# A change to a kernel

A Trainium2 kernel in Tile. Each change is traced through the code before it is run; then its result is given, and at the end why.

## The inputs

From the reference program:

~~~python
D_MODEL = 1024
BATCH = 1
SEQ = 1024
DEPTH = 2
D_INNER = 2 * D_MODEL
D_MLSTM = D_INNER // 2
D_RET = D_INNER - D_MLSTM
N_HEADS_MLSTM = 4
N_HEADS_RET = 4
HD_M = D_MLSTM // N_HEADS_MLSTM
HD_R = D_RET // N_HEADS_RET
CONV_K = 4
CHUNK = 64
EPS = 1e-6
ROPE_BASE = 10000.0
D_IN_PROJ = 5 * D_MLSTM + 2 * N_HEADS_MLSTM + 4 * D_RET
kernel_name = 'hybrid_mlstm_retention_parallel_heads'
_drawn_inputs = setup_inputs
def setup_inputs(seed: int = 0) -> dict:
    key = jax.random.key(seed)
    ks = jax.random.split(key, 16)
    f32 = jnp.float32
    x = jax.random.normal(ks[0], (BATCH, SEQ, D_MODEL), f32)
    c = jax.random.normal(ks[1], (BATCH, D_MODEL), f32)
    offset = jax.random.randint(ks[2], (BATCH, 1), 0, 4096, dtype=jnp.int32)
    positions = offset + jnp.arange(SEQ, dtype=jnp.int32)[None, :]
    w_ada = jax.random.normal(ks[3], (DEPTH, D_MODEL, 3 * D_MODEL), f32) * (0.5 * D_MODEL ** -0.5)
    b_ada = jax.random.normal(ks[4], (DEPTH, 3 * D_MODEL), f32) * 0.02
    norm_g = 1.0 + 0.02 * jax.random.normal(ks[5], (DEPTH, D_MODEL), f32)
    w_in = jax.random.normal(ks[6], (DEPTH, D_MODEL, D_IN_PROJ), f32) * (D_MODEL ** -0.5)
    conv_w = jax.random.normal(ks[7], (DEPTH, CONV_K, 2 * D_MLSTM), f32) * (CONV_K ** -0.5)
    conv_b = jax.random.normal(ks[8], (DEPTH, 2 * D_MLSTM), f32) * 0.02
    b_igate = jax.random.normal(ks[9], (DEPTH, N_HEADS_MLSTM), f32) * 0.1
    b_fgate = (jnp.linspace(3.0, 6.0, N_HEADS_MLSTM, dtype=f32)[None, :]
               + 0.1 * jax.random.normal(ks[10], (DEPTH, N_HEADS_MLSTM), f32))
    gn_m = 1.0 + 0.02 * jax.random.normal(ks[11], (DEPTH, D_MLSTM), f32)
    gn_r = 1.0 + 0.02 * jax.random.normal(ks[12], (DEPTH, D_RET), f32)
    w_out = jax.random.normal(ks[13], (DEPTH, D_INNER, D_MODEL), f32) * (D_INNER ** -0.5)
    final_g = 1.0 + 0.02 * jax.random.normal(ks[14], (D_MODEL,), f32)
    return {'x': x, 'c': c, 'positions': positions, 'w_ada': w_ada, 'b_ada': b_ada,
            'norm_g': norm_g, 'w_in': w_in, 'conv_w': conv_w, 'conv_b': conv_b,
            'b_igate': b_igate, 'b_fgate': b_fgate, 'gn_m': gn_m, 'gn_r': gn_r,
            'w_out': w_out, 'final_g': final_g}
def setup_inputs(seed=0):
    import zlib
    import numpy as np
    out = dict(_drawn_inputs(seed))
    spreads = {}
    factors = {'norm_g': 6.316,
     'conv_b': 64.0,
     'b_igate': 200.0,
     'gn_m': 22.254,
     'gn_r': 8.0,
     'final_g': 24.489}
    for name, (base, spread) in spreads.items():
        noise = np.random.default_rng([zlib.crc32(name.encode()), seed]).standard_normal(out[name].shape)
        drawn = base * np.exp(spread * noise) if base else spread * noise
        out[name] = __import__('jax').numpy.asarray(drawn.astype(out[name].dtype))
    for name, factor in factors.items():
        out[name] = (out[name] * factor).astype(out[name].dtype)
    return out
~~~

## The kernel

This version passes the check below. Parts that the changes do not touch are left out, as marked.

~~~python
import math
from contextlib import ExitStack
import numpy as np
import concourse.bass as bass
import concourse.tile as tile
from concourse import mybir
from concourse.masks import make_identity
from concourse._compat import with_exitstack
F32 = mybir.dt.float32
F32R = mybir.dt.float32r
I32 = mybir.dt.int32
AF = mybir.ActivationFunctionType
ALU = mybir.AluOpType
PSUM = bass.MemoryType.PSUM
DRAM = bass.MemoryType.DRAM
P = 128
D = 1024
T = 1024
DEPTH = 2
HD = 256
NH = 4
KT = D // P
HALF = 512
CH = 256
NCH = T // CH
EPS = 1e-6
OFF_MQ, OFF_MK, OFF_MV, OFF_MO, OFF_MZ, OFF_I = 0, 1024, 2048, 3072, 4096, 5120
OFF_RQ, OFF_RK, OFF_RV, OFF_RZ = 5128, 6152, 7176, 8200
MAG_Q = 1.5 * 2.0 ** 17
MAG_I = 1.5 * 2.0 ** 23
BIG = 1e30
NB = 59
NACC = 12
NW = 5
NR = 12
WHOLE = (0, 3)
def place(t):
    return t % 2 if t // 2 in WHOLE else 0
def span(j):
    return CH if j in WHOLE else P
GAMMA = [1.0 - 2.0 ** (-5.0 - h) for h in range(NH)]
C_FREQ = 0
C_GS = 1
C_EPS = 9
C_KS = 17
N_CONST = 29
def shape_constants():
    c = np.zeros((P, N_CONST), np.float32)
    step = np.arange(128, dtype=np.float32) * (np.float32(1.0) / np.float32(127.0))
    c[:, C_FREQ] = np.float32(1.0) / (10000.0 ** step.astype(np.float64)).astype(np.float32)
    p = np.arange(P, dtype=np.float64)
    for h in range(NH):
        for tt in range(2):
            c[:, C_GS + 2 * h + tt] = GAMMA[h] ** (-(p + 128 * tt))
            c[:, C_EPS + 2 * h + tt] = EPS * 256.0 * GAMMA[h] ** (-2.0 * (p + 128 * tt))
            c[:, C_KS + 3 * h + tt] = GAMMA[h] ** (CH - p - 128 * tt)
        c[:, C_KS + 3 * h + 2] = GAMMA[h] ** (P - p)
    return c
def two_pi_split():
    c = 1.0 / (2.0 * math.pi)
    def top(v):
        m, e = math.frexp(v)
        return math.ldexp(round(m * 4096.0) / 4096.0, e)
    c1 = top(c)
    c2 = top(c - c1)
    return c1, c2, float(np.float32(c - c1 - c2))
@with_exitstack
def tile_hybrid_trunk(ctx, tc, x, xt, c, positions, w_ada, b_ada, norm_g, w_in, w_blk, w_val, conv_w, conv_b,
                      b_igate, b_fgate, gn_m, gn_r, w_out, final_g, consts, out):
    nc = tc.nc
    V, A, G, PE, Q = nc.vector, nc.scalar, nc.gpsimd, nc.tensor, nc.sync
    x = x[0]
    out = out[0]
    cst = ctx.enter_context(tc.tile_pool(name="cst", bufs=1))
    big = ctx.enter_context(tc.tile_pool(name="big", bufs=NB))
    wrk = ctx.enter_context(tc.tile_pool(name="wrk", bufs=2))
    dpool = ctx.enter_context(tc.tile_pool(name="dram", bufs=1, space=DRAM))
    pp = ctx.enter_context(tc.tile_pool(name="pp", bufs=4, space=PSUM))
    pa = ctx.enter_context(tc.tile_pool(name="pa", bufs=4, space=PSUM))
    uid = [0]
    def nm(s):
        uid[0] += 1
        return f"{s}_{uid[0]}"
    def bt(dt=F32, n=512):
        return big.tile([P, n], dt, tag="b", name=nm("b"))
    def wt(tag, n, bufs, dt=F32):
        t = wrk.tile([P, 516 if tag == "acc" else n], dt, tag=tag, bufs=bufs, name=nm(tag))
        return t[:, 0:n] if tag == "acc" else t
    def ps_a():
        return pa.tile([P, 512], F32, tag="a", name=nm("pa"))
    def ps_x():
        return pp.tile([P, 512], F32, tag="x", bufs=2, name=nm("px"))
    def ps_z():
        return pp.tile([P, 512], F32, tag="z", bufs=2, name=nm("pz"))
    turn = [0]
    def ps_p():
        turn[0] ^= 1
        return ps_x() if turn[0] else ps_z()
    def f(ap):
        return ap.bitcast(F32)
    planned = [False]
    def late(ins):
        if planned[0]:
            tc.keep_in_program_order(ins)
        return ins
    class Later:
        def __getattr__(self, name):
            call = getattr(nc.vector, name)
            return lambda *a, **k: late(call(*a, **k))
    clock = [0]
    pending = []
    def launch(gen, delay=0, last=0):
        uid[0] += 1
        pending.append([clock[0] + delay, uid[0] + last * 1000000, gen])
    def tick():
        clock[0] += 1
        while True:
            due = [p for p in pending if p[0] <= clock[0]]
            if not due:
                return
            p = min(due, key=lambda q: (q[0], q[1]))
            try:
                p[0] = clock[0] + next(p[2])
            except StopIteration:
                pending.remove(p)
    def begin(gen):
        launch(gen, next(gen), 1)
    def drain():
        while pending:
            tick()
    def run_units(gen):
        for _ in gen:
            tick()
    def mm3(o, lt, rt, start, stop, more=False):
        PE.matmul(o, lt[0], rt[0], start=start, stop=False, skip_group_check=more)
        PE.matmul(o, lt[0], rt[1], start=False, stop=False, skip_group_check=more)
        PE.matmul(o, lt[1], rt[0], start=False, stop=stop, skip_group_check=more)
    ident = cst.tile([P, P], F32, tag="ident", name="ident")
    make_identity(nc, ident)
    ones = cst.tile([P, 1], F32, tag="ones", name="ones")
    V.memset(ones, 1.0)
    mhalf = cst.tile([P, 4], F32, tag="mhalf", name="mhalf")
    V.memset(mhalf, -0.5)
    rmask = cst.tile([P, 384], F32, tag="rmask", name="rmask")
    V.memset(rmask, 1.0)
    ones_r = cst.tile([P, P], F32R, tag="ones_r", name="ones_r")
# ... lines 147 to 149 left out
    kc = cst.tile([P, N_CONST], F32, tag="kc", name="kc")
    Q.dma_start(kc, consts)
    xdr = [dpool.tile([D, HALF], F32, name=f"xdr{i}") for i in range(2)]
    ndr = [[[dpool.tile([8, 32, HALF], F32, name=f"ndr{l}_{h}_{i}") for i in range(2)] for h in range(8)]
           for l in range(DEPTH)]
    gdr = [[[[dpool.tile([P, HALF], F32, name=f"gdr{l}_{h}_{m}_{i}") for i in range(2)] for m in range(2)]
            for h in range(8)] for l in range(DEPTH)]
    kdr = [[[dpool.tile([HD, HALF], F32, name=f"kdr{l}_{h}_{i}") for i in range(2)] for h in range(8)]
           for l in range(DEPTH)]
    qdr, kfr = ([[[dpool.tile([HD, HALF], F32, name=f"{n}{l}_{h}_{i}") for i in range(2)] for h in range(8)]
                 for l in range(DEPTH)] for n in ("qdr", "kfr"))
    vdr = [[[dpool.tile([2 * CH, HD], F32, name=f"vdr{l}_{h}_{j}") for j in range(NCH)] for h in range(8)]
           for l in range(DEPTH)]
    gbd = [dpool.tile([P, HALF], F32, name=f"gbd{i}") for i in range(2)]
    mdr = [dpool.tile([NH, T], F32, name=f"mdr{l}") for l in range(DEPTH)]
    ring = [cst.tile([P, 4 * 258], F32R, tag=f"ring{i}", name=f"ring{i}") for i in range(2)]
# ... lines 166 to 168 left out
    gsh = [cst.tile([P, 2, KT], F32, tag=f"gsh{l}", name=f"gsh{l}") for l in range(DEPTH)]
    def load_ada_rows(l):
        rows = wt("rows", P, 2)
        Q.dma_start(rows[0:8, :], norm_g[l].rearrange("(r c) -> r c", c=P))
        Q.dma_start(rows[8:32, :], b_ada[l].rearrange("(r c) -> r c", c=P))
        return rows
    def load_head_rows(l):
        rows = wt("rows", P, 2)
        Q.dma_start(rows[0:16, :], conv_b[l].rearrange("(r c) -> r c", c=P))
        Q.dma_start(rows[16:80, :], conv_w[l].rearrange("t (r c) -> (t r) c", c=P))
        Q.dma_start(rows[80:88, :], gn_m[l].rearrange("(r c) -> r c", c=P))
        Q.dma_start(rows[88:96, :], gn_r[l].rearrange("(r c) -> r c", c=P))
        bg = cst.tile([P, 1], F32, tag=f"bg{l}", name=f"bg{l}")
        Q.dma_start(bg[0:4, :], b_fgate[l].unsqueeze(1))
        Q.dma_start(bg[32:36, :], b_igate[l].unsqueeze(1))
        return rows, bg
    def ada_cols(l, rows):
        cl = cst.tile([P, P], F32, tag=f"cols{l}", name=f"cols{l}")
        bg = None
        pt = ps_a()
        PE.transpose(pt[:, 0:32], rows[0:32, :], ident[0:32, 0:32])
        V.tensor_copy(cl[:, 0:8], pt[:, 0:8])
        V.tensor_copy(cl[:, 104:128], pt[:, 8:32])
        cols[l] = (cl, bg)
# ... lines 193 to 205 left out
    def gn_col(l, h, ct):
        return cols[l][0][:, 88 + 2 * h + ct:89 + 2 * h + ct]
    cact = cst.tile([P, KT], F32, tag="cact", name="cact")
    cth = cst.tile([P, KT], F32, tag="cth", name="cth")
    def load_cact(crow):
        pt = ps_a()
        PE.transpose(pt[:, 0:8], crow[0:8, :], ident[0:8, 0:8])
        A.activation(cth, pt[:, 0:8], AF.Tanh, scale=0.5)
        V.scalar_tensor_tensor(cact, cth, 1.0, pt[:, 0:8], ALU.add, ALU.mult)
        V.tensor_scalar(cact, cact, 0.5, None, ALU.mult)
    def finish_gsh(l, k, n, psh, psc):
        cl = cols[l][0]
        V.tensor_tensor(gsh[l][:, 1, k:k + n], psh, cl[:, 104 + k:104 + k + n], ALU.add)
        t1 = wt("sm1", 4, 2)[:, 0:n]
        V.scalar_tensor_tensor(t1, psc, 1.0, cl[:, 112 + k:112 + k + n], ALU.add, ALU.add)
        V.tensor_tensor(gsh[l][:, 0, k:k + n], t1, cl[:, k:k + n], ALU.mult)
    def ada_load(l, g):
        raws = []
        for kk in range(KT):
            raw = bt()
            Q.dma_start(raw.rearrange("p (w c) -> p w c", w=2),
                        w_ada[l, kk * P:(kk + 1) * P].rearrange("p (w c) -> p w c", c=D)[:, 0:2, g * 256:(g + 1) * 256])
            raws.append(raw)
        return raws
    def ada_group(raws, acc, kks):
        for kk in kks:
            if kk == 0:
                V.tensor_scalar(acc, raws[0], cact[:, 0:1], None, ALU.mult)
            else:
                V.scalar_tensor_tensor(acc, raws[kk], cact[:, kk:kk + 1], acc, ALU.mult, ALU.add)
    def ada_sums(l, g, acc, pt):
        for which in range(2):
            for i in range(2):
                PE.matmul(pt[:, 4 * g + 2 * which + i:4 * g + 2 * which + i + 1],
                          acc[:, which * 256 + i * P:which * 256 + (i + 1) * P], ones, start=True, stop=True)
    def ada_rows(l, c0, accs):
        acc = wt("acc", 512, NACC)
        accs.append(acc)
        for k in range(KT):
            raw = wt("acc", 512, NACC)
            Q.dma_start(raw, w_ada[l, k * P:(k + 1) * P, c0:c0 + 512])
            yield 2
            if k == 0:
                late(V.tensor_scalar(acc, raw, cact[:, 0:1], None, ALU.mult))
            else:
                late(V.scalar_tensor_tensor(acc, raw, cact[:, k:k + 1], acc, ALU.mult, ALU.add))
    def ada_columns_later(l):
        cl = cols[l][0]
        for half in range(2):
# ... lines 255 to 270 left out
        for half in range(2):
# ... lines 272 to 290 left out
    def adaptive(l, gcol, gb):
        if l + 1 < DEPTH:
            yield from ada_columns_later(l + 1)
            yield from gate_cols(l, gcol)
        else:
            yield from gate_rows(l)
    def gate_cols(l, gcol):
        for half in range(2):
            accs = []
            yield from ada_rows(l, 2 * D + half * 512, accs)
            yield 2
            pt = ps_a()
            for i in range(4):
                PE.matmul(pt[:, i:i + 1], accs[0][:, i * P:(i + 1) * P], ones, start=True, stop=True)
            V.tensor_tensor(gcol[:, 4 * half:4 * half + 4], pt[:, 0:4],
                            cols[l][0][:, 120 + 4 * half:124 + 4 * half], ALU.add)
            yield 1
    def norm_scale(xt, sst, ccs=(0, 1), act_rows=(), rows=range(4)):
        for tt in rows:
            for cc in ccs:
                if tt in act_rows:
                    A.activation(xt[tt][cc], xt[tt][cc], AF.Copy, scale=sst[tt])
                else:
                    V.tensor_scalar(xt[tt][cc], xt[tt][cc], sst[tt], None, ALU.mult)
    def norm_transpose(xt, k):
        pt = ps_a()
        for tt in range(4):
            PE.transpose(pt[:, tt * P:(tt + 1) * P], xt[tt][k // 4][:, (k % 4) * P:(k % 4 + 1) * P], ident)
        return pt
    def norm_evac(l, pt, k, on_act=False):
        hf = wt("acc", 512, NACC)
        if on_act:
            A.activation(hf, pt, AF.Identity, scale=gsh[l][:, 0, k:k + 1], bias=gsh[l][:, 1, k:k + 1])
        else:
            V.tensor_scalar(hf, pt, gsh[l][:, 0, k:k + 1], gsh[l][:, 1, k:k + 1], ALU.mult, ALU.add)
        return hf
    def w_block(l, c0, p):
        return w_blk[l, (c0 - 8 * (c0 > OFF_I)) // P, p]
    def ring_load(src):
        r = wt("R", 512, NR)
        Q.dma_start(r, src)
        return r
    def high(r, h=None):
        h = wt("wH", 512, NW, F32R) if h is None else h
        A.copy(h, r)
        return h
    def low(h, r, eng=G):
        lo = wt("R", 512, NR, F32R)
        eng.tensor_tensor(lo, r, f(h), ALU.subtract)
        return lo
    def split_w(r, eng=G, h=None):
        h = high(r, h)
        return tiles4(h, low(h, r, eng))
    def tiles4(h, r):
        return [(h[:, a * P:(a + 1) * P], r[:, a * P:(a + 1) * P]) for a in range(4)]
    def load_w(l, c0):
        res = []
        for r in [ring_load(w_block(l, c0, p)) for p in range(2)]:
            res += split_w(r)
        return res
    def half_block(pt, w, hT, half, k0, k1):
        for k in range(k0, k1):
            mm3(pt, w[k], hT[k][half], k == 0, k == KT - 1)
    def proj_units(w, hT, evac):
        for half in range(2):
            pt = ps_p()
            for k0 in (0, 4):
                half_block(pt, w, hT, half, k0, k0 + 4)
                if k0:
                    evac(half, pt)
                yield
    rdr = [[dpool.tile([P, HALF], F32, name=f"rdr{i}{j}") for i in range(2)] for j in range(2)]
    def rotary_tables():
        V = Later()
# ... lines 365 to 368 left out
        for n in range(4):
# ... lines 370 to 389 left out
            parts = ((1, 0.0, tmp), (0, 0.25, a1))
            for which, sh, dst in parts:
                if sh:
                    V.tensor_scalar(turn, turn, sh, None, ALU.add)
# ... lines 394 to 396 left out
                V.tensor_scalar(dst, dst, 0.49999994, -0.49999994, ALU.min, ALU.max)
            for which, sh, dst in parts:
                Q.dma_start(rdr[which][i][:, cs], dst)
            yield 1
    def gate_raw(l):
        gr = wt("wgr", KT * 8, 1)
        Q.dma_start(gr.rearrange("p (k g) -> p k g", k=KT),
                    w_in[l, :, OFF_I:OFF_I + 8].rearrange("(k p) g -> p k g", p=P))
        return gr
    def gate_weights(gr):
        wg = (wt("cH", 516, 1, F32R)[:, 0:KT * 36], wt("cL", 516, 1, F32R)[:, 0:KT * 36])
        gr3 = gr.rearrange("p (k g) -> p k g", k=KT)
        w3 = [w.rearrange("p (k g) -> p k g", k=KT) for w in wg]
        for w in w3:
            late(A.activation(w[:, :, 4:32], ones.unsqueeze(1).to_broadcast([P, KT, 28]), AF.Copy, scale=0.0))
        for a, b in ((0, 4), (32, 0)):
            late(A.copy(w3[0][:, :, a:a + 4], gr3[:, :, b:b + 4]))
            late(V.tensor_tensor(w3[1][:, :, a:a + 4], gr3[:, :, b:b + 4], f(w3[0][:, :, a:a + 4]), ALU.subtract))
        return wg
    def gate_units(wg, hT, pgs):
        for half in range(2):
            pg = ps_a()
            for k in range(KT):
                mm3(pg[0:36, :], [w[:, k * 36:(k + 1) * 36] for w in wg], hT[k][half], k == 0, k == KT - 1)
            pgs.append(pg)
            yield
    def gate_chain(l, pgs, gt):
        V = Later()
        bg = cols[l][1]
        COL = wt("COL", 8 * 16, 1)
# ... lines 427 to 431 left out
        for half in range(2):
# ... lines 433 to 442 left out
        for half in range(2):
# ... lines 444 to 446 left out
        for half in range(2):
# ... lines 448 to 451 left out
            V.tensor_tensor(lf[0:4], lf[0:4], lfq[0:4], ALU.subtract)
            bq, br = e, wt("zt", 512, 1) if half else wt("n", 512, 1)
            yield 1
            V.tensor_tensor_scan(bq[0:4], on4[0:4], lfq[0:4], prev.get("bq", 0.0), ALU.mult, ALU.add)
# ... lines 456 to 477 left out
        for half in range(2):
# ... lines 479 to 484 left out
        ME = wt("ME", 32, 1)
# ... lines 486 to 508 left out
        V.tensor_tensor(we, we, eul4[:, :, 0:6, 0], ALU.mult)
        gt.update(C4=C4, eul4=eul4, em3=em3, wi=wi, we=we, dc=dc)
    def gate_z(src, g, sign=1.0):
        th = wt("acc", 512, NACC)
        A.activation(th, src, AF.Tanh, scale=0.5 * sign)
        V.scalar_tensor_tensor(g, th, 1.0, src, ALU.add, ALU.mult)
    def gate_o(src, g, store, sign=1.0):
        th = wt("acc", 512, NACC)
        A.activation(th, src, AF.Tanh, scale=0.5 * sign)
        V.scalar_tensor_tensor(g, th, 1.0, g, ALU.add, ALU.mult)
        late(Q.dma_start(store, g))
    def z_evac(res, m):
        def evac(half, pz):
            res[m][half] = wt("acc", 512, NACC)
            gate_z(pz, res[m][half])
        return evac
    def o_evac(res, m, store):
        def evac(half, po):
            gate_o(po, res[m][half], store[m][half])
        return evac
    def zcol(hg, m):
        return (OFF_MZ if hg < 4 else OFF_RZ) + (hg % 4) * HD + m * P
    def ocol(hg, m):
        return OFF_MO + hg * HD + m * P
# ... lines 533 to 535 left out
        def whole(pair):
            t = wt("acc", 512, NACC)
            V.tensor_tensor(t, f(pair[0]), f(pair[1]), ALU.add)
            return t
        def keep(name, t):
            pair = (bt(F32R), bt(F32R))
            split_to(pair, t)
            F[name].append(pair)
# ... lines 544 to 559 left out
    POOL_LOW = ("S1", "S3", "a22")
    PRODUCT = {"a11": ("X", "11"), "S1": ("Z", "U1"), "S2": ("X", "U2"), "a12": ("Y", "21"), "S4": ("Z", "22"),
               "S3": ("X", "U3"), "a22": ("X", "U4")}
    VNAMES = ("a12", "a11", "S2", "S1", "S3", "a22", "S4")
    def slot_order(kinds):
        slots, held = [], []
        for j, kind in enumerate(kinds):
            if kind == "v":
                slots += [(j, n, part) for n in VNAMES for part in range(2)]
                continue
            follow = j + 1 < len(kinds) and kinds[j + 1] != "v"
            slots += [(j, "a11", 0), (j, "S1", 0)] + held + [(j, "S2", 0), (j, "a12", 0)]
            slots += [(j, n, 0) for n in (("S4", "S3") if follow else ("S3", "S4", "a22"))]
            held = [(j, "a22", 0)] if follow else []
        return slots
    class Feeder:
        def __init__(self, now, jobs, slots):
            self.events, self.forms, self.now = [], {}, now
            at = [{} for _ in jobs]
            for t, (j, n, part) in enumerate(slots):
                at[j].setdefault(n, t)
            for j, add in enumerate(jobs):
                add(self, j, at[j])
            self.events.sort(key=lambda e: e[0])
            self.run()
        def run(self):
            while self.events and self.events[0][0] <= self.now:
                self.events.pop(0)[1]()
        def step(self):
            self.now += 1
            self.run()
        def take(self, j, n):
            return self.forms.pop((j, n))()
        def quad(self, blk, at, u):
            raw, r, h = {}, {}, {}
            a11, a12, a21, a22 = blk[0][0], blk[0][1], blk[1][0], blk[1][1]
            def ev(t, fn, *args):
                self.events.append((t, lambda: fn(*args)))
            def load(n, src):
                raw[n] = ring_load(src)
            def add(n, src):
                G.dma_start(raw[n], src, accum_op=ALU.add)
            def total(n, one, two):
                raw[n] = raw[one]
                V.tensor_tensor(raw[n], raw[one], raw[two], ALU.add)
            def hi(n):
                h[n] = high(raw[n])
            def lo(n, eng):
                r[n] = low(h[n], raw[n], eng)
# ... lines 609 to 628 left out
    def pair_forms(l, cols2):
        def add(feed, j, at):
            blk = [[w_block(l, c, kh) for kh in range(2)] for c in cols2]
            r, h = feed.quad(blk, at, 1)
            feed.forms.update({(j, n): lambda n=n: tiles4(h[n], r[n]) for n in at})
        return add
    def vpair_forms(l, heads):
        def add(feed, j, at):
            got = [feed.quad([[w_val[l, h, kh * 2 + kp] for kh in range(2)] for h in heads], at, 2)
                   for kp in range(2)]
            feed.forms.update({(j, n): lambda n=n: [(h[n][:, a * HD:(a + 1) * HD], r[n][:, a * HD:(a + 1) * HD])
                                                    for r, h in got for a in range(2)] for n in at})
        return add
    def pair_product(F, done, loose=False, conv=False):
        bank, keep, full = {}, {}, {}
        def halo(n, pt):
            if conv:
                V.tensor_copy(full[n][:, 0:3], pt[:, HALF - 3:HALF])
        def product(n, part, w):
# ... lines 648 to 653 left out
            with tc.high_priority():
# ... lines 655 to 658 left out
                elif n == "a12":
                    c = keep["a11"] if loose else bank["Y"]
                    V.tensor_tensor(c, bank["Y"], keep["a11"], ALU.add)
                    halo("S2", c)
                    done(0, 0, c)
                elif n == "S3":
                    V.tensor_tensor(keep["S1"], bank["X"], keep["S1"], ALU.add)
                    done(1, 1, full["S1"] if conv else keep["S1"])
                elif n == "S4":
                    V.tensor_tensor(keep["S2"], bank["Z"], keep["S2"], ALU.add)
                    done(0, 1, full["S2"] if conv else keep["S2"])
                else:
                    halo("S1", bank["X"])
                    done(1, 0, bank["X"])
        return product
    def vpair_product(l, F, heads):
        banks, keeps = [{}, {}], [{}, {}]
        def store(part, i, half, src):
            vH, vL = (wt("acc", 512, NACC, F32R) for _ in range(2))
            A.activation(vH, src, AF.Copy, scale=-1.0 if i else 1.0)
            yield 1
            if i:
                V.scalar_tensor_tensor(vL, src, -1.0, f(vH), ALU.mult, ALU.subtract)
            else:
                V.tensor_tensor(vL, src, f(vH), ALU.subtract)
            yield 1
            dst = vdr[l][heads[i]][half * 2 + part].rearrange("(i t p) c -> i p t c", i=2, p=P)
            for o, v in zip(dst, (vH, vL)):
                late(Q.dma_start(o, f(v).rearrange("p (t c) -> p t c", t=2)))
        def product(n, part, w):
            b, form = PRODUCT[n]
# ... lines 690 to 701 left out
            with tc.high_priority():
                if n == "a11":
                    c = wt("acc", 512, NACC)
                    A.copy(c, bank["X"])
                    V.tensor_tensor(c, bank["Y"], c, ALU.add)
                    launch(store(part, 0, 0, c))
                elif n in ("S1", "S2"):
                    keep[n] = wt("acc", 512, NACC)
                    A.copy(keep[n], bank[b])
                elif n == "S3":
                    V.tensor_tensor(keep["S1"], bank["X"], keep["S1"], ALU.add)
                    launch(store(part, 1, 1, keep["S1"]))
                elif n == "S4":
                    V.tensor_tensor(keep["S2"], bank["Z"], keep["S2"], ALU.add)
                    launch(store(part, 0, 1, keep["S2"]))
                else:
                    launch(store(part, 1, 0, bank["X"]))
        return product
    def z_gate(src, g, sign, store=None):
        th = wt("acc", 512, NACC)
        A.activation(th, src, AF.Tanh, scale=0.5 * sign)
        yield 1
        V.scalar_tensor_tensor(g, th, 1.0, src, ALU.add, ALU.mult)
        if store is not None:
            yield 1
            late(Q.dma_start(store, g))
    def o_gate(src, g, store, sign, wait=0):
        th = wt("acc", 512, NACC)
        A.activation(th, src, AF.Tanh, scale=0.5 * sign)
        yield 1 + wait
        V.scalar_tensor_tensor(g, th, 1.0, g, ALU.add, ALU.mult)
        yield 1
        late(Q.dma_start(store, g))
    def z_done(store):
        def done(m, half, src):
            launch(z_gate(src, wt("acc", 512, NACC), -1.0 if m else 1.0, store[m][half]))
        return done
    def zo_done(store):
        g, got = {}, {}
        def done(o, half, src):
            got[o, half] = src
            if not o:
                g[half] = wt("acc", 512, NACC)
                launch(z_gate(src, g[half], 1.0))
            if (1 - o, half) in got:
                launch(o_gate(got[1, half], g[half], store[half], -1.0, 1 - o))
        return done
    def split_to(dst, src, eng=G):
        A.copy(dst[0], src)
        eng.tensor_tensor(dst[1], src, f(dst[0]), ALU.subtract)
    def conv_chain(l, hg, which, m, half, pt):
        cl = cols[l][0]
        ct = which * 8 + hg * 2 + m
        acc = wt("acc", 512, NACC)
        o = 3 * half
        A.activation(acc, pt[:, o:o + HALF], AF.Identity, bias=cl[:, 8 + ct:9 + ct], scale=cl[:, 72 + ct:73 + ct])
        yield 1
        for d in range(1, 4):
            wcol = cl[:, 24 + 16 * (3 - d) + ct:25 + 16 * (3 - d) + ct]
            e = 0 if half else d
            V.scalar_tensor_tensor(acc[:, e:], pt[:, o + e - d:o + HALF - d], wcol, acc[:, e:], ALU.mult, ALU.add)
        yield 1
        th = wt("acc", 512, NACC)
        A.activation(th, acc, AF.Tanh, scale=0.5)
        yield 1
        V.scalar_tensor_tensor(acc, th, 1.0, acc, ALU.add, ALU.mult)
        yield 1
        spill(acc, l, hg, which, m, half)
    def k_store(src, l, hg, m, half):
        zt = wt("acc", 512, NACC)
        n = HALF - half * CH
        a = n // P
        V.transpose(zt[:, 0:n].rearrange("p (b a c) -> p a b c", a=a, c=32),
                    src[:, 0:n].rearrange("p (a b c) -> p a b c", a=a, c=32))
        late(Q.dma_start(kdr[l][hg][half][m * P:(m + 1) * P, 0:n], zt[:, 0:n]))
    def k_load(l, hg, j):
        half = j // 2
        a = 2 if half else 4
        kr = wt("acc", 512, NACC)
        src = kdr[l][hg][half].rearrange("(b i) t -> i b t", i=32)
        for tb in range(4):
            o = tb * a * 32 + (j % 2) * 64
            Q.dma_start(kr[tb * 32:(tb + 1) * 32, :].rearrange("i (b c) -> i b c", c=64), src[:, :, o:o + 64])
        return kr
    def k_split(kr, hg, j, kt, gt):
        h, ml = hg % 4, hg < 4
        k3 = kr.rearrange("p (b t c) -> p t b c", t=2, c=32)
        kH, kL = bt(F32R), bt(F32R)
        kt[j] = (kH.rearrange("p (a b) -> p a b", a=2), kL.rearrange("p (a b) -> p a b", a=2))
        for tt in range(2):
            if ml:
                s = gt["we"][:, h, 2 * j + tt:2 * j + tt + 1]
            else:
                e = C_KS + 3 * h + (tt if j in WHOLE else 2)
                s = kc[:, e:e + 1]
            dH, dL = (x[:, tt, :].rearrange("p (b c) -> p b c", c=32) for x in kt[j])
            late(A.activation(dH, k3[:, tt], AF.Copy, scale=s))
            late(V.scalar_tensor_tensor(dL, k3[:, tt], s, f(dH), ALU.mult, ALU.subtract))
    def spill(src, l, hg, which, m, half):
        dst = (kfr if which else qdr)[l][hg][half].rearrange("(a p) t -> a p t", p=P)
        if which:
            k_store(src, l, hg, m, half)
        late(Q.dma_start(dst[m], src))
    def conv_done(l, hg, which):
        late_one = []
        def one(m, half, src, delay=0):
            launch(conv_chain(l, hg, which, m, half, src), delay)
        def done(m, half, src):
            if m and half:
                late_one.append(src)
                return
            one(m, half, src)
            if m:
                one(1, 1, late_one[0], 1)
        return done
    def rot_done(l, hg, which, cosT, sinT):
        got = {}
        def chain(half):
            p0, n1 = got[0, half], got[1, half]
            for m, (one, two, op) in enumerate(((cosT, sinT, ALU.add), (sinT, cosT, ALU.subtract))):
                s, a = wt("acc", 512, NACC), wt("acc", 512, NACC)
                V.tensor_tensor(a, n1, two[half], ALU.mult)
                V.tensor_tensor(s, p0, one[half], ALU.mult)
                V.tensor_tensor(s, s, a, op)
                yield 1
                spill(s, l, hg, which, m, half)
        def done(m, half, src):
            got[m, half] = src
            if (1 - m, half) in got:
                launch(chain(half), 1 - half)
        return done
    def load_rotary(rot):
        for which in range(2):
            for i in range(2):
                t = wt("dm", 512, 2) if which == 0 else wt("nd", 516, 1) if i == 0 else bt()
                Q.dma_start(t[:, 0:HALF], rdr[which][i])
                A.activation(t[:, 0:HALF], t[:, 0:HALF], AF.Sin, scale=2.0 * math.pi)
                rot[which].append(t[:, 0:HALF])
    busy = [False]
    TABLE = ("q0 k0 d0 t0", "", "v0", "Q0 K0 m0 d1", "s0 k1", "S0", "m1 q1 K1", "v1", "Q1", "V001 t1", "S1 k2 q2", "U01",
             "s1 d2 K2", "v2 Q2", "V10 U2 m2", "S2", "t2 d3", "V11 U3 k3", "s2 q3", "v3 K3", "Q3 m3", "V20 U4",
             "S3", "", "V21 U5", "", "", "", "V30", "V31", "")
    RELEASE = 22
    def attention(l, hg, gt):
        h, ml = hg % 4, hg < 4
        W = HD + 2 if ml else HD
        sds = [None] * NCH
        nrm = [None] * NCH
        st = {"state": None, "cf": None}
        qs, kx, kt, vs = ([None] * NCH for _ in range(4))
        raws = {}
        def load_qk(what, j):
            if j < NCH:
                raw = raws[what, j] = wt("acc", 512, NACC)
                dr = kfr if what == "k" else qdr
                Q.dma_start(raw.rearrange("p (a t) -> p a t", a=2),
                            dr[l][hg][j // 2].rearrange("(a p) t -> p a t", p=P)[:, :, (j % 2) * CH:(j % 2 + 1) * CH])
        def split_qk(what, j):
            if j < NCH:
                raw = raws.pop((what, j))
                t = wt("q", 1024, 2, F32R) if what == "q" else wt("kc", 1024, 1, F32R)
                (kx if what == "k" else qs)[j] = t
                split_to((t[:, 0:512], t[:, 512:1024]), raw)
        def load_v(j):
            if j < NCH:
                r = ring3[taken[0] % 2]
                taken[0] += 1
                Q.dma_start(f(r[:, :, 0:HD]), vdr[l][hg][j].rearrange("(a p) c -> p a c", p=P))
                vs[j] = (r[:, 0:2], r[:, 2:4])
        dms = {}
        def dm_load(j):
            if ml and j < NCH:
                dm = dms[j] = wt("dm", 512, 2)[:, 0:384]
                Q.dma_start(dm[:, 0:256], mdr[l][h:h + 1, j * CH:(j + 1) * CH].to_broadcast([P, CH]))
                if j in WHOLE:
                    Q.dma_start(dm[:, 256:384], mdr[l][h:h + 1, j * CH + P:(j + 1) * CH].to_broadcast([P, P]))
        def dm_make(j):
            if ml and j < NCH:
                dm = dms[j]
                for tt, (a, b) in enumerate(((0, 256), (256, 384)) if j in WHOLE else ((0, 128), (128, 256))):
                    late(G.affine_select(dm[:, a:b], dm[:, a:b], [[1, b - a]], ALU.is_ge, BIG, base=0, channel_multiplier=-1))
                    late(A.activation(dm[:, a:b], dm[:, a:b], AF.Exp, scale=-1.0, bias=gt["C4"][:, 2 * j + tt, 0, h:h + 1]))
        def piece(t, i, dt, a, n):
            o = i * 512 + dt * CH + a
            return t[:, o:o + n]
        def diagonal(pd, j, tt):
            for dt in range(2):
                qd = qs[j].rearrange("p (i m t) -> p i m t", i=2, m=2)[:, :, dt, tt * P:(tt + 1) * P]
                for i in range(2):
                    PE.matmul(pd, piece(kx[j], i, dt, tt * P, P), qd, start=dt == 0 and i == 0,
                              stop=dt == 1 and i == 1)
        def scores(j):
            dmat = dms.pop(j) if ml else rmask
            ps = ps_a()
            sd = wt("acc", 512, NACC)
            sc = [gt["eul4"][:, h, 2 * j + tt, 0:1] if ml else
                  kc[:, C_GS + 2 * h + place(2 * j + tt):C_GS + 2 * h + place(2 * j + tt) + 1] for tt in range(2)]
            if j in WHOLE:
# ... lines 900 to 929 left out
        def update(tiles):
# ... lines 931 to 937 left out
            for dt in range(2):
# ... lines 939 to 945 left out
                else:
                    dec = gt["dc"][:, h, tiles[0] - 2:tiles[0] - 1] if ml else float(np.float32(GAMMA[h] ** P))
                    V.scalar_tensor_tensor(cf[:, dt, 0:W], cf[:, dt, 0:W], dec, pu[:, 0:W], ALU.mult, ALU.add)
            st["state"] = new
# ... lines 950 to 953 left out
        def values(j, tts):
# ... lines 955 to 971 left out
            for tt in tts:
                pi = None
                if j > 0:
# ... lines 975 to 981 left out
                    if ml:
                        A.activation(nd3[:, tt, 0:W], pi[:, 0:W], AF.Copy,
                                     scale=gt["wi"][:, h, 2 * j + tt - 2:2 * j + tt - 1])
                acc = not ml and j > 0
                po = pi if acc else ahead[tt] if j == 0 else ps_a()
# ... lines 987 to 992 left out
                if ml:
                    if j > 0:
                        launch(gather(nd3[:, tt, 0:W], po[:, 0:W]), 1)
                    else:
                        A.copy(nd3[:, tt, 0:W], po[:, 0:W])
# ... lines 998 to 1000 left out
            if not ml:
                launch(normalise(j, tts, src), 1)
            elif tts[-1] == 1:
                launch(normalise(j, (0, 1), [nd3[:, tt, 0:HD] for tt in range(2)]), 1)
        def gather(nd, po):
            V.tensor_tensor(nd, po, nd, ALU.add)
            return
            yield
        def normalise(j, tts, src):
# ... lines 1010 to 1017 left out
            if ml:
                den = st["nd"][:, :, HD]
                r = wt("qd", 2, 2)
                V.scalar_tensor_tensor(r, den, -1.0, den, ALU.mult, ALU.max)
                V.tensor_tensor(r, r, gt["em3"][:, h, 2 * j:2 * j + 2], ALU.max)
                V.scalar_tensor_tensor(va, r, EPS, r, ALU.mult, ALU.mult)
                V.tensor_tensor(va, va, mv3[:, :, 1], ALU.add)
# ... lines 1025 to 1030 left out
            nmu = wt("nmu", 2, 2)[:, 0:n]
            late(V.scalar_tensor_tensor(nmu, mv3[:, a:b, 0], -1.0, rs, ALU.mult, ALU.mult))
            for i, tt in enumerate(tts):
                late(A.activation(nrm[j][:, tt, :], src[tt], AF.Identity, scale=rs[:, i:i + 1], bias=nmu[:, i:i + 1]))
            if tts[-1] == 1:
                yield 1
                yield from finish(j)
        def finish(j):
            half = j // 2
            z = wt("zt", 512, 1)
            late(V.transpose(z.rearrange("p (b t c) -> p t b c", b=8, c=32), nrm[j].rearrange("p a (b c) -> p a b c", c=32)))
            yield 1
            for tb in range(4):
                src = z[tb * 32:(tb + 1) * 32, :].rearrange("p (b t) -> p b t", b=8)
                o = tb * P + (j % 2) * 64
                late(Q.dma_start(ndr[l][hg][half][:, :, o:o + 64].rearrange("b j t -> j b t"), src))
        krs = {}
        def kt_load(j):
            krs[j] = k_load(l, hg, j)
        def kt_split(j):
            k_split(krs.pop(j), hg, j, kt, gt)
        def run(what):
            op, a = what[0], [int(x) for x in what[1:]]
# ... lines 1054 to 1084 left out
        def __init__(self, l):
            self.l, self.yT, self.fetched, self.ready = l, [None] * 16, [], []
            self.todo = [(half, cc, k) for half in range(2) for cc in range(2) for k in (*range(8, 16), *range(8))]
        def fetch(self, n=1):
            for half, cc, k in self.todo[:n]:
                raw = ring_load(w_out[self.l, k * P:(k + 1) * P, cc * 512:(cc + 1) * 512])
                yr = gr = None
                if cc == 0:
                    hg, ct = k // 2, k % 2
                    yr, gr = wt("acc", 512, NACC), wt("acc", 512, NACC)
                    Q.dma_start(yr, ndr[self.l][hg][half].rearrange("b j t -> (b j) t")[ct * P:(ct + 1) * P])
                    Q.dma_start(gr, gdr[self.l][hg][ct][half])
                self.fetched.append((cc, k, raw, yr, gr))
            del self.todo[:n]
        def make(self, n=1):
            for cc, k, raw, yr, gr in self.fetched[:n]:
                if cc == 0:
                    hg, ct = k // 2, k % 2
                    g4 = gr.rearrange("p (a b c) -> p a b c", a=4, c=32)
                    V.tensor_tensor(g4, yr.rearrange("p (b a c) -> p a b c", a=4, c=32), g4, ALU.mult)
                    y2 = (bt(F32R), bt(F32R))
                    gn = gn_col(self.l, hg, ct)
                    A.activation(y2[0], gr, AF.Copy, scale=gn)
                    V.scalar_tensor_tensor(y2[1], gr, gn, f(y2[0]), ALU.mult, ALU.subtract)
                    self.yT[k] = y2
                wH = high(raw)
                self.ready.append((self.yT[k], (wH, low(wH, raw, G if cc else V))))
            del self.fetched[:n]
        def take(self):
            self.make(2 - len(self.ready))
            self.fetch(3 - len(self.fetched))
            return self.ready.pop(0)
    def out_units(l, half, cc, loads, evac, alone=0):
        banks = [ps_a() if cc else ps_p() for _ in range(4)]
        def product(k, piece, i):
            y, w = piece
            if l == 0:
                cs = slice(i * P, (i + 1) * P)
                mm3(banks[i], (w[0][:, cs], w[1][:, cs]), y, k == 0, k == 15)
            else:
                ts = slice(i * P, (i + 1) * P)
                mm3(banks[i], (y[0][:, ts], y[1][:, ts]), w, k == 0, k == 15)
# ... lines 1127 to 1160 left out
    def keep_rows(half, xn):
        def keep(ct):
            z = wt("acc", 512, NACC)
            V.transpose(z.rearrange("p (b c) -> p b c", c=32), xn[ct].rearrange("p (b c) -> p b c", c=32))
            Q.dma_start(xdr[half][ct * P:(ct + 1) * P, :], z)
        return keep
    def residual_rows(half, cc, tt):
        xr = bt()
        src = xdr[half].rearrange("(g i) (b j) -> b i g j", i=32, j=32)[:, :, cc * 16:(cc + 1) * 16, :]
        for b in range(4):
            Q.dma_start(xr[b * 32:(b + 1) * 32, :].rearrange("i (g j) -> i g j", j=32), src[4 * tt + b])
        return xr
    def residual_later(half, cc, ready):
        for tt in range(4):
            yield 2
            ready.append(residual_rows(half, cc, tt))
    def row_evac(gb, xnew, ss, done=None, ready=()):
        def evac(half, cc, tt, bank):
            xr = ready[tt] if done else residual_rows(half, cc, tt)
            tmp = wt("acc", 512, NACC)
            V.tensor_tensor(tmp, bank, gb[cc], ALU.mult)
            V.tensor_tensor(xr, xr, tmp, ALU.add)
            xnew[tt][cc] = xr
            if done and tt:
                done(tt - 1)
            A.activation(tmp, xr, AF.Square, accum_out=ss[:, tt, cc:cc + 1])
            if done:
                roots[tt] = final_root(ss, tt)
                if tt == 3:
                    done(tt)
        return evac
    def new_ss():
        return cst.tile([P, 8], F32, tag="ss", bufs=2, name=nm("ss")).rearrange("p (a b) -> p a b", a=4)
    def row_rstd(ss, tag, rows=(0, 1, 2, 3)):
        n = len(rows)
        s = cst.tile([P, 4], F32, tag=tag, bufs=2, name=nm("s"))[:, 0:n]
        V.tensor_tensor(s, ss[:, rows[0]:rows[-1] + 1, 0], ss[:, rows[0]:rows[-1] + 1, 1], ALU.add)
        rs = cst.tile([P, 4], F32, tag=tag + "r", bufs=2, name=nm("rs"))
        V.tensor_scalar(s, s, 1.0 / D, EPS, ALU.mult, ALU.add)
        G.tensor_tensor(rs[:, 0:n], s, mhalf[:, 0:n], ALU.pow)
        return [rs[:, tt:tt + 1] for tt in range(n)]
    def norm_later(l, xn, sq, hT, half, keep, gaps):
# ... lines 1203 to 1206 left out
        s = cst.tile([P, 4], F32, tag="nrm", bufs=2, name=nm("s"))
        rs = cst.tile([P, 4], F32, tag="nrmr", bufs=2, name=nm("rs"))
# ... lines 1209 to 1218 left out
        R = bt()
# ... lines 1220 to 1229 left out
    def final_scale(xn, rs, tt, half, fg):
        row = half * 4 + tt
        for cc in range(2):
            if cc:
                V.scalar_tensor_tensor(xn[tt][cc], xn[tt][cc], rs, fg[1], ALU.mult, ALU.mult)
            else:
                A.activation(xn[tt][cc], xn[tt][cc], AF.Copy, scale=rs)
            store = A if row == 7 and cc == 0 else Q
            store.dma_start(out[row * P:(row + 1) * P, cc * 512:(cc + 1) * 512], xn[tt][cc])
    roots = {}
    def final_root(ss, tt):
        s, rs = (cst.tile([P, 4], F32, tag=t, bufs=2, name=nm(t))[:, 0:1] for t in ("nrm", "nrmr"))
        V.tensor_scalar(s, ss[:, tt, 0:1], ss[:, tt, 1:2], EPS * D, ALU.add, ALU.add)
        G.tensor_tensor(rs, s, mhalf[:, 0:1], ALU.pow)
        return rs
    def final_later(xn, ss, half, fg):
        for tt in range(4):
            yield 2
            final_scale(xn, final_root(ss, tt), tt, half, fg)
    def gains_later(xn, fg):
        for tt in range(4):
            yield 2
            V.tensor_tensor(xn[tt][0], xn[tt][0], fg[0], ALU.mult)
# ... lines 1253 to 1256 left out
    def load_x(half):
        xt = [[bt() for _ in range(2)] for _ in range(4)]
        for tt in range(4):
            row = half * 4 + tt
            for cc in range(2):
                Q.dma_start(xt[tt][cc], x[row * P:(row + 1) * P, cc * 512:(cc + 1) * 512])
        return xt
    def w_raw(col, p):
        return ring_load(w_block(0, col, p))
# ... lines 1266 to 1287 left out
    for l in range(DEPTH):
        gt = {}
        gp = [[None, None], [None, None]]
        wf = [[], [], []]
# ... lines 1292 to 1298 left out
        def first(half, k, parts=(0, 1)):
            hH, hL = hT[k][half]
            for i, w in enumerate(wf):
                if 0 in parts:
                    if k == 0:
                        pf[i][half] = ps_p() if i < 2 else ps_a()
                    PE.matmul(pf[i][half], w[k][0], hH, start=k == 0, stop=False)
                    PE.matmul(pf[i][half], w[k][1], hH, start=False, stop=False)
            for i, w in enumerate(wf):
                if 1 in parts:
                    PE.matmul(pf[i][half], w[k][0], hL, start=False, stop=k == KT - 1)
# ... lines 1310 to 1394 left out
        for half in range(2):
# ... lines 1396 to 1398 left out
        if l == 0:
            for r in ring3:
                late(A.activation(r[:, :, HD:HD + 2], ident[:, 0:8].rearrange("p (a c) -> p a c", a=4), AF.Copy,
                                  scale=0.0))
                late(A.copy(r[:, 0:2, HD:HD + 1], rmask[:, 254:256].unsqueeze(2)))
        F = {}
        launch(build_forms(hT, F))
        run_units(gate_units(wg, hT, pgs))
        launch(gate_chain(l, pgs, gt), 1)
        if l == 0:
            launch(rotary_tables(), 7)
            ada_cols(1, load_ada_rows(1))
            head_cols(1, load_head_rows(1))
# ... lines 1412 to 1415 left out
        plan = ("v45 v67 z4 q4 k4 z5 q5 k5 v01 q6 k6 q7 z6 k7 q0 a10 k0 v23 q1 k1 a11 q2 k2 q3 a20 k3 z7 a21 a30 a31",
                "v45 z4 q4 k4 q5 k5 v67 q6 k6 z5 q7 k7 v01 q0 k0 z6 a10 q1 k1 v23 q2 k2 a11 q3 k3 a20 z7 a21 a30 a31")[l]
        jobs = [(w[0], [int(d) for d in w[1:]]) for w in plan.split()]
        def job_forms(job):
            what, arg = job
            if what == "v":
                return vpair_forms(l, arg)
            if what in "za":
                h = arg[0]
                c = (zcol(h, 0), zcol(h, 1)) if what == "z" else (zcol(h, arg[1]), ocol(h, arg[1]))
                return pair_forms(l, c)
            h, which = arg[0], what == "k"
            c = ((OFF_RK if which else OFF_RQ) if h > 3 else (OFF_MK if which else OFF_MQ)) + h % 4 * HD
            return pair_forms(l, (c, c + P))
        slots = slot_order([what for what, _ in jobs])
        feed = Feeder(-1, [job_forms(j) for j in jobs], slots)
        launch(adaptive(l, gcol, gb), 2 if l else 30)
        def job_product(what, arg):
            h = arg[0]
            if what == "v":
                return vpair_product(l, F, arg)
            if what == "z":
                return pair_product(F, z_done(gdr[l][h]))
            if what == "a":
                return pair_product(F, zo_done(gdr[l][h][arg[1]]))
            which = int(what == "k")
            if h == 4 and not which:
                load_rotary(rot)
            if h > 3:
                return pair_product(F, rot_done(l, h, which, *rot), True)
            return pair_product(F, conv_done(l, h, which), conv=True)
        going, forms, left = {}, {}, {}
        loads = OutLoads(l)
        for j, n, part in slots:
            left[j] = left.get(j, 0) + 1
        for j, n, part in slots:
            if j not in going:
                going[j] = job_product(*jobs[j])
            feed.step()
            if part == 0:
                forms[j] = feed.take(j, n)
            going[j](n, part, forms[j])
            tick()
            if sum(left.values()) == 5:
                loads.fetch(2)
            elif sum(left.values()) == 3:
                loads.make()
            left[j] -= 1
            if left[j] == 0 and jobs[j][0] == "k":
                launch(attention(l, jobs[j][1][0], gt), 4, 1)
        nhT = [[None, None] for _ in range(KT)]
        if l == DEPTH - 1:
            fg = []
            for i in range(2):
                gb.append(bt())
                Q.dma_start(gb[i], gbd[i])
            for cc in range(2):
                t = bt()
                Q.dma_start(t, final_g[cc * 512:(cc + 1) * 512].unsqueeze(0).to_broadcast([P, 512]))
                V.tensor_scalar(t, t, math.sqrt(D), None, ALU.mult)
                fg.append(t)
        for half in range(2):
            if l < DEPTH - 1:
                xn, sq = [None] * KT, bt()
                keep = keep_rows(half, xn)
                evac = column_evac(gcol, xn, sq, keep)
                run_units(out_units(l, half, 0, loads, evac))
                run_units(out_units(l, half, 1, loads, evac, 2 if half else 0))
                launch(norm_later(l + 1, xn, sq, nhT, half, keep, (1, 2, 0) if half else (3, 3, 11)))
                continue
            xn = [[None, None] for _ in range(4)]
            ss = new_ss()
            run_units(out_units(l, half, 0, loads, row_evac(gb, xn, ss)))
            launch(gains_later(xn, fg))
            if half == 0:
                run_units(out_units(l, half, 1, loads, row_evac(gb, xn, ss)))
                launch(final_later(xn, ss, half, fg))
            else:
                ready = []
                launch(residual_later(1, 1, ready))
                last = row_evac(gb, xn, ss, lambda tt: final_scale(xn, roots[tt], tt, 1, fg), ready)
                run_units(out_units(l, half, 1, loads, last, 4))
        hT = nhT
_INS = ['x', 'xt', 'c', 'positions', 'w_ada', 'b_ada', 'norm_g', 'w_in', 'w_blk', 'w_val', 'conv_w', 'conv_b', 'b_igate', 'b_fgate',
        'gn_m', 'gn_r', 'w_out', 'final_g']
_OUTS = [((1, T, D), 'float32')]
def kernel(**inputs):
    import numpy as _np
    import concourse.bacc as _bacc
    from concourse.bass_utils import run_bass_kernel_spmd as _run
    nc = _bacc.Bacc("TRN2", target_bir_lowering=False, num_devices=1, dynamic_dma_scratch_size=1024)
    arrays, args = {}, []
# ... lines 1508 to 1512 left out
    for name in _INS:
        a = _np.ascontiguousarray(laid[name] if name in laid else inputs[name])
        arrays[f"in_{name}_dram"] = a
        args.append(nc.dram_tensor(f"in_{name}_dram", a.shape, mybir.dt.from_np(a.dtype), kind="ExternalInput").ap())
    a = shape_constants()
    arrays["in_consts_dram"] = a
    args.append(nc.dram_tensor("in_consts_dram", a.shape, mybir.dt.from_np(a.dtype), kind="ExternalInput").ap())
    for i, (shape, dtype) in enumerate(_OUTS):
        dt = mybir.dt.from_np(_np.dtype(dtype))
        args.append(nc.dram_tensor(f"out_{i}_dram", shape, dt, kind="ExternalOutput").ap())
# ... lines 1523 to 1528 left out
~~~

## The check

Each version is built for the chip and then run in the instruction-level simulator with its race detector on. The run must end, and the outputs must be finite and agree with the reference within bounds. A version can fail by a data race, a semaphore race, a deadlock, NaN or inf, wrong values, a read of memory that it has not written, or a refusal by the build. The simulator fills memory that was never written with NaN and refuses most reads of bytes that still belong to an earlier tile. Tile gives a tile its slot at its first write; tiles of one tag take their slots in the order in which the code first writes them, while other ready work may be reordered; a deadlock over slots is found when the kernel is built.

## Change 1, to the kernel above

~~~diff
--- before.py
+++ after.py
@@ -766,14 +766,14 @@
         yield 1
         V.scalar_tensor_tensor(acc, th, 1.0, acc, ALU.add, ALU.mult)
         yield 1
-        spill(acc, l, hg, which, m, half)
+        yield from spill(acc, l, hg, which, m, half)
     def k_store(src, l, hg, m, half):
         zt = wt("acc", 512, NACC)
         n = HALF - half * CH
         a = n // P
         V.transpose(zt[:, 0:n].rearrange("p (b a c) -> p a b c", a=a, c=32),
                     src[:, 0:n].rearrange("p (a b c) -> p a b c", a=a, c=32))
-        late(Q.dma_start(kdr[l][hg][half][m * P:(m + 1) * P, 0:n], zt[:, 0:n]))
+        return lambda: late(Q.dma_start(kdr[l][hg][half][m * P:(m + 1) * P, 0:n], zt[:, 0:n]))
     def k_load(l, hg, j):
         half = j // 2
         a = 2 if half else 4
@@ -799,8 +799,10 @@
             late(V.scalar_tensor_tensor(dL, k3[:, tt], s, f(dH), ALU.mult, ALU.subtract))
     def spill(src, l, hg, which, m, half):
         dst = (kfr if which else qdr)[l][hg][half].rearrange("(a p) t -> a p t", p=P)
+        store = k_store(src, l, hg, m, half) if which else None
+        yield 1
         if which:
-            k_store(src, l, hg, m, half)
+            store()
         late(Q.dma_start(dst[m], src))
     def conv_done(l, hg, which):
         late_one = []
@@ -824,7 +826,8 @@
                 V.tensor_tensor(s, p0, one[half], ALU.mult)
                 V.tensor_tensor(s, s, a, op)
                 yield 1
-                spill(s, l, hg, which, m, half)
+                done = spill(s, l, hg, which, m, half)
+                launch(done, next(done))
         def done(m, half, src):
             got[m, half] = src
             if (1 - m, half) in got:
@@ -1462,7 +1465,7 @@
                 loads.make()
             left[j] -= 1
             if left[j] == 0 and jobs[j][0] == "k":
-                launch(attention(l, jobs[j][1][0], gt), 4, 1)
+                launch(attention(l, jobs[j][1][0], gt), 5, 1)
         nhT = [[None, None] for _ in range(KT)]
         if l == DEPTH - 1:
             fg = []
~~~

### Trace

1. Hunks in order.
 - `conv_chain` ends in `yield from spill(...)` instead of a call.
 - `k_store` still allocates `zt` (tag "acc", `NACC` = 12) and transposes on VectorE, but returns a lambda that issues the `kdr` DMA.
 - `spill` becomes a generator: transpose, `yield 1`, then the `kdr` store and the `qdr`/`kfr` store.
 - `rot_done.chain` starts the generator with `next(done)` and launches the remainder.
 - The attention launch delay goes from 4 to 5.
 - Touched: tag "acc", DRAM `kdr`, `kfr`, `qdr`, the sync DMA queue, the tick order. No PSUM bank and no shape changes.

2. Names and Python mechanics. Does `done = spill(...)` break the `def done(m, half, src)` below it? The assignment sits in `chain`, so it is local there; the outer `done` belongs to `rot_done` and `chain` never calls it. In `launch(done, next(done))` the argument is evaluated first, runs the transpose and gives 1, so the entry is due at `clock[0] + 1`. `m` and `half` are parameters of `spill`, and `s` is passed as `src`, so a later trip of the m loop does not rebind them. The lambda holds `zt`, `l`, `hg`, `half`, `m`, `n` of its own `k_store` call. For q, `store` is None and `if which:` guards the call. Both printed callers of `spill` now drive the generator, so no store is dropped there.

3. Can `tick` mishandle an entry launched from inside a generator? `due` is rebuilt on each pass, and the new entry at clock+1 is not due in the same tick. `pending.remove(p)` compares lists holding distinct generators and removes the right one. The loop ends.

4. Does attention read `kdr`/`kfr` before the code has written them, for a conv head? Let the last slot, `a22`, run at clock c. `done(1,0)` launches chain (1,0) with delay 0 and then (1,1) with delay 1. The following `tick` sets c+1 and both are due. Steps: `activation` at c+1, taps at c+2, tanh at c+3, `scalar_tensor_tensor` at c+4, transpose at c+5, stores at c+6. `launch(attention(...), 5, 1)` comes after that tick, at clock c+1, hence due at c+6. The key is `(q[0], q[1])`: equal times, and attention's number carries `last * 1000000`, so both stores are issued first. With the old delay of 4 it would have been c+5, before them; the changed 5 closes it. The unconditional `late(Q.dma_start(dst[m], src))` follows the same timing.

5. The same for a rotary head. `a22` gives `done(1,0)`, and `launch(chain(0), 1)` is due at c+1. It computes m=0 at c+1, transposes and computes m=1 at c+2, transposes m=1 at c+3. The m=0 stores run at c+3 and the m=1 stores at c+4. Attention starts no earlier than c+6. The DRAM tiles come from `dpool`, so the write-to-read dependence is tracked once the write is earlier in the code. This closes with two ticks to spare.

6. The q blocks finish in an earlier job than k of the same head (plan "q4 k4", "q0 a10 k0"), at least seven slots before, so one extra tick for `qdr` is harmless.

7. Does the attention shift delay `finish`, so that `OutLoads.fetch` reads `ndr` too soon? The fetch order is `range(8, 16)` and then `range(8)`, so the last head, k = 6 and 7, is fetched about the 15th. Layer 0 has 4 v jobs of 14 slots and 26 others of 7, 238 in all; k3 ends near slot 212 and attention starts about 218. V11 is row 17 of `TABLE`, about 235, with normalise and finish a few ticks later. Fetch of k = 6 comes some 12 takes into `out_units`, whose yields are left out, as is the `busy` handling in the attention body. One tick against that distance gives no printed failure.

8. Slots of "acc" are the main question. For a conv k, chains (1,0) and (1,1) advance together. At c+3 to c+4 they hold two `acc` and two `th`: four. At c+5 to c+6 they hold two `acc` and two `zt`: again four, one tick longer. Previously each `zt` was stored in the same step. The peak of the chain itself is unchanged.

9. Rotary k followed by a v job (k5 v01 in layer 0) is denser, because S3, S4, a22 are consecutive. `chain(1)` starts at c and `chain(0)` at c+1. At c+2 the order by number is: chain(1) transposes m=1, chain(0) transposes m=0 and allocates its second `s` and `a`, and only then the launched remainder of chain(1) m=0 stores. Held just before that store: `s`, `zt`, `s`, `zt` of chain(1) and `s`, `zt`, `s`, `a` of chain(0), eight, plus the a11 sum: nine. The parent had about half of that.

10. Can that close a cycle? Other holders are an earlier head's raw loads and score tile, and the adaptive `acc` with its `raw`, so twelve may be reached. A wait for a slot is a deadlock only if the release needs the waiting tile or work that is ordered behind the write that waits. The delayed store reads only `s` and `zt`, both written already, and it runs on the sync queue. A sync DMA that the store is ordered behind must not need a slot that only this store frees. The adaptive generator was launched long before and its raw load sorts ahead of the chains' allocations in that tick; attention steps carry the large number and sort after the stores. So between the last chain allocation and the store no printed sync load needs a new slot, and the store can drain and free the slots. VectorE waiting for a slot does not hold the store.

11. The conv case by the same test: at c+6 the entries before the stores are older generators, and attention's loads come after. Product code between c+5 and c+6 may allocate keeps, written by ScalarE or VectorE, not by the sync queue; the stores still do not depend on them. Feeder loads use tag "R", whose forms do not read the spilled tiles. How `keep_in_program_order` treats plain DMAs is not printed, and `quad` and `run` are partly left out, so this closes on the printed lines with a residue.

12. Races and values: `src` is read by VectorE and then by DMA, and never written after `spill` starts, in either chain. The transposed layout and the slices `0:n` are unchanged. Tile supplies the waits between the transpose and the DMA, so splitting the two in the code leaves that dependence in place.

13. Weighing: the changed delay keeps stores before loads, exactly at c+6 for conv heads, through the `last` key. The riskiest access is attention's first read of `kfr`/`kdr`, closed by that ordering. The remaining risk is a slot deadlock on "acc" through unseen lines. The forecast is that the version passes.

Verdict before the run: it passes the check (chance of passing: 64 in 100).

### Result

The version passed the check.

## Why change 1 passed

A near version produced NaN or inf:

~~~text
NonfiniteError: kfr0_1_0_253 has 32768 nan elements, 50%
~~~

From that version to this one:

~~~diff
--- before.py
+++ after.py
@@ -1466,5 +1466,5 @@
             left[j] -= 1
             if left[j] == 0 and jobs[j][0] == "k":
-                launch(attention(l, jobs[j][1][0], gt), 4, 1)
+                launch(attention(l, jobs[j][1][0], gt), 5, 1)
         nhT = [[None, None] for _ in range(KT)]
         if l == DEPTH - 1:
~~~

The place most easily broken is attention's first read of the spilled k tiles. Take a conv head, its last `a22` product at clock c. Both remaining `conv_chain` generators start at c+1; the transpose now runs at c+5 and, after the added `yield 1` in `spill`, the stores to `kdr` and `kfr` come at c+6. `launch(attention(l, jobs[j][1][0], gt), 5, 1)` is called at c+1, so attention is due at c+6, and `last * 1000000` sorts it behind the stores.

With 4 it is due at c+5, one tick early. Its load then precedes the store in the code, and Tile cannot make a read wait for a write that comes later. The message fits: `kfr0_1_0_253` is layer 0, head 1, half 0. One k load covers 128 × 2 × 256 = 65536 elements, and 32768 is one `m` block, most likely `m = 1`, the one `a22` feeds. Rotary heads finish their stores at c+4 and survive either delay. That head 0 escaped is likely because `busy` held its attention back; that body is left out.

The deciding rule comes from the code: `tick` orders by due time, then number.

On a chip. No chip run of this version is shown, and a pass in the simulator leaves that open.

The trace in hindsight. Step 4 decided it: stores at c+6, attention at c+6 and sorted last. Step 6 is false in "at least seven slots before": in layer 1, `q1 k1 v23` puts the two `a22` slots five apart. The q stores at six ticks still precede attention at eleven. Step 10 is false in "no printed sync load needs a new slot": an earlier head's `load_qk` and `k_load` allocate "acc" and issue on `Q`, and their large number places them after a chain's allocation but before its store in the next tick. The build met no deadlock, so that doubt is settled for this version. Steps 7, 10 and 11 leaned on left-out lines.

To carry over. When a yield is added before a store in a tick-scheduled generator, recount the tick of the last store and of the first reader's launch, including the tie-break, for the slowest producer.
